# A change to a kernel

A Trainium2 kernel in raw Bass for eight cores. Each change is traced through the code before it is run; then its result is given, and at the end why.

## The inputs

From the reference program:

~~~python
D_MODEL = 1024
BATCH = 8
SEQ = 4096
DEPTH = 2
D_MIX = D_MODEL
D_A = D_MIX // 2
D_B = D_MIX - D_A
CHUNK = 128
H_A = 4
HD_A = D_A // H_A
H_B = 4
HD_B = D_B // H_B
CONV_W = 31
D_FF = 4 * D_MODEL
IN_COLS = 2 * D_A + 2 * D_B
EPS = 1e-6
def setup_inputs(seed: int = 0) -> dict:
    key = jax.random.key(seed)
    ks = jax.random.split(key, 20)
    f32 = jnp.float32
    nrm = lambda k, shape, scale: jax.random.normal(k, shape, f32) * scale
    return {
        "x": jax.random.normal(ks[0], (BATCH, SEQ, D_MODEL), f32),
        "norm1_g": 1.0 + nrm(ks[1], (DEPTH, D_MODEL), 0.05),
        "w_in": nrm(ks[2], (DEPTH, D_MODEL, IN_COLS), D_MODEL ** -0.5),
        "sgu_ln_g": 1.0 + nrm(ks[3], (DEPTH, D_A), 0.05),
        "sgu_ln_b": nrm(ks[4], (DEPTH, D_A), 0.02),
        "sgu_w": nrm(ks[5], (DEPTH, H_A, CHUNK, CHUNK), CHUNK ** -0.5),
        "sgu_b": 1.0 + nrm(ks[6], (DEPTH, H_A, CHUNK), 0.1),
        "conv_w": nrm(ks[7], (DEPTH, CONV_W, D_B), CONV_W ** -0.5),
        "conv_b": nrm(ks[8], (DEPTH, D_B), 0.02),
        "conv_ln_g": 1.0 + nrm(ks[9], (DEPTH, D_B), 0.05),
        "conv_ln_b": nrm(ks[10], (DEPTH, D_B), 0.02),
        "w_out": nrm(ks[11], (DEPTH, D_MIX, D_MODEL), D_MIX ** -0.5),
        "norm2_g": 1.0 + nrm(ks[12], (DEPTH, D_MODEL), 0.05),
        "w_ff1": nrm(ks[13], (DEPTH, D_MODEL, D_FF), D_MODEL ** -0.5),
        "w_ff2": nrm(ks[14], (DEPTH, D_FF, D_MODEL), D_FF ** -0.5),
        "final_g": 1.0 + nrm(ks[15], (D_MODEL,), 0.05),
    }
~~~

## The kernel

This version passes the check below. Parts that the changes do not touch are left out, as marked.

~~~python
import numpy as np
from contextlib import ExitStack
import concourse.bass as bass
import concourse.mybir as mybir
from concourse.bass_utils import run_bass_kernel_spmd
F32 = mybir.dt.float32
BF16 = mybir.dt.bfloat16
AF = mybir.ActivationFunctionType
ALU = mybir.AluOpType
AX = mybir.AxisListType
D = 1024
T = 4096
TB = 1024
NB = T // TB
DFF = 4096
EPS = 1e-6
NSLOT = 8
KW = 31
PH = 4
NM = TB // PH
NQ = (KW - 1 + PH - 1) // PH + 1
HALO = NQ - 1
NS = NQ * PH
O_G1, O_G2, O_GF, O_SLG, O_SLB, O_CB, O_CG, O_CBE = 0, 16, 32, 40, 48, 56, 88, 120
NPV = 152
T_WS, T_BIAS, T_TAP = 0, 1024, 2048
NPT = 2048 + 32 * NS
LI = 2
SLOTS = 8
FILLS = [("wi", 2), ("wi", 3), ("wi", 1), ("wi", 0)] + [("tap", g) for g in range(4)] + [("wo", 0), ("wo", 1)]
SEVEN = FILLS[:]
# ... lines 32 to 35 left out
KEPT_NO = {f: k for k, f in enumerate(FILLS)}
V_BANK = (0, 1, 3, 1, 0, 1, 4, 5)
MEAN_BANK = (2, 0, 3, 3)
VAR_BANK = (2, 6)
U_BANK = ((2, 3), (3, 7), (7, 6), (0, 1))
SGU_BANK = ((1, 5), (4, 2), (5, 3), (2, 5))
OUT_BANK = (4, 0, 7, 6, 2, 1, 3)
def seven(i, q):
    return i >= LI and q in (1, 2)
def fills_of(i):
    return SEVEN if i >= LI else FILLS
ALL_FILLS = [(i, f) for i in range(LI * NB) for f in fills_of(i)]
PLACE = {key: n for n, key in enumerate(ALL_FILLS)}
def slot_of(i, *fill):
    return PLACE[(i, fill)] % SLOTS
def done_with(i, fill):
    kind = fill[0]
    if kind == "wi":
        return {2: ("proj", i, 1, 3), 3: ("proj", i, 1, 3), 1: ("v", i, 7), 0: ("u", i, 3, 1)}[fill[1]]
    if kind == "tap":
        return ("conv", i, fill[1])
    if kind == "wo":
        return ("wout", i, 1, 4 * fill[1] + 3)
    if kind in ("w1", "s"):
        return ("product", "p3", i, fill[1], 3) if seven(i, fill[1]) else ("ff1", i, fill[1], 1, 4 * fill[2] + 3)
    return ("ff2", i, fill[1], 1, 4 * fill[2] + 3)
def fill_before(i, *fill):
    n = PLACE[(i, fill)] - SLOTS
    return ALL_FILLS[n] if n >= 0 else None
def slot_before(i, *fill):
    prior = fill_before(i, *fill)
    return done_with(*prior) if prior else None
def following(na, nb):
    out = [[] for _ in range(na)]
    ia = ib = 0
    while ia < na or ib < nb:
        if ib >= nb or (ia < na and ia * nb <= ib * na):
            ia += 1
        else:
            out[ia - 1].append(ib)
            ib += 1
    return out
class Counts:
    def __init__(self, nc, stack, known):
        self.nc, self.stack, self.known = nc, stack, known
        self.handle, self.value, self.now = {}, {}, {}
    def sem(self, kind):
        if kind not in self.handle:
            self.handle[kind] = self.stack.enter_context(self.nc.semaphore("s_" + kind))
        return self.handle[kind]
    def tick(self, kind, *key, by=1):
        self.value[kind] = self.value.get(kind, 0) + by
        self.now[(kind,) + key] = self.value[kind]
        return self.sem(kind), by
    def dma(self, kind, *key):
        return self.tick(kind, *key, by=16)
class Waits:
    def __init__(self, engine, counts):
        self.engine, self.counts, self.seen = engine, counts, {}
    def wait_ge(self, kind, *key):
        v = self.counts.known.get((kind,) + key)
        if v is None:
            assert not self.counts.known, (kind,) + key
            return
        if self.seen.get(kind, 0) < v:
            self.engine.wait_ge(self.counts.sem(kind), v)
            self.seen[kind] = v
def build_once(known):
    nc = bass.Bass("TRN2", target_bir_lowering=False)
    xT = nc.dram_tensor("xT", [D, T], F32, kind="ExternalInput").ap()
    w_in = nc.dram_tensor("w_in", [2 * D, 2048], F32, kind="ExternalInput").ap()
    w_out = nc.dram_tensor("w_out", [2 * D, D], F32, kind="ExternalInput").ap()
    w_ff1 = nc.dram_tensor("w_ff1", [2 * D, DFF], F32, kind="ExternalInput").ap()
    w_ff2 = nc.dram_tensor("w_ff2", [2 * DFF, D], F32, kind="ExternalInput").ap()
    pv_d = nc.dram_tensor("pv", [128, NPV], F32, kind="ExternalInput").ap()
    pt_d = nc.dram_tensor("pt", [128, NPT], F32, kind="ExternalInput").ap()
    outT = nc.dram_tensor("outT", [D, T], F32, kind="ExternalOutput").ap()
    tapd = nc.dram_tensor("tapd", [8, 128, 4096], BF16, kind="Internal").ap()
    spd = nc.dram_tensor("spd", [4, PH, 128, NM], BF16, kind="Internal").ap()
    gad = nc.dram_tensor("gad", [4, PH, 128, NM], BF16, kind="Internal").ap()
    wbd = nc.dram_tensor("wbd", [LI, len(FILLS), 128, 4096], BF16, kind="Internal").ap()
    ssd = nc.dram_tensor("ssd", [LI, 4, 2, 128, 4096], BF16, kind="Internal").ap()
    st = ExitStack()
    C = Counts(nc, st, known)
    def sb(name, shape, dt):
        return st.enter_context(nc.sbuf_tensor(name, shape, dt))
    X = sb("X", [128, 8, TB], F32)
    H = sb("H", [128, 8, TB], BF16)
    MIX = sb("MIX", [128, 8, TB], BF16)
    U = sb("U", [128, 4, TB], BF16)
    VN = sb("VN", [128, 8, 512], BF16)
    Fb = sb("F", [128, 2, 8, 512], BF16)
    GP = sb("GP", [128, 4, PH, HALO + NM], BF16)
    TAIL = sb("TAIL", [128, 2, 4, PH, HALO], BF16)
    SIG = sb("SIG", [128, 2, 512], F32)
    RT = sb("RT", [128, 2, 512], F32)
    SQ = sb("SQ", [128, 2, 1024], BF16)
    CS = sb("CS", [128, 2, NM], BF16)
    NSD = sb("NSD", [128, 2, 512], F32)
    W = sb("W", [128, SLOTS, 8, 512], BF16)
    TP8 = sb("TP8", [128, 32, 128], BF16)
    NSF = sb("NSF", [128, 512], F32)
    PV = sb("PV", [128, NPV], F32)
    TAPS = sb("TAPS", [128, 32, NS], BF16)
    MASK = sb("MASK", [128, 32], BF16)
    WM = sb("WM", [128, 8, 128], BF16)
    ADD = sb("ADD", [128, 8, 128], F32)
    ONESB = sb("ONESB", [128, 128], BF16)
    SEL = sb("SEL", [128, 128], BF16)
    ONESJ = sb("ONESJ", [128, 128], BF16)
    NEGJ = sb("NEGJ", [128, 128], BF16)
    CBS = sb("CBS", [128, 8], F32)
    CBC = sb("CBC", [128, 32], F32)
    ST = sb("ST", [128, 8, 6], F32)
    MV = sb("MV", [128, 8, 2], F32)
    SDV = sb("SDV", [128, 8], F32)
    RV = sb("RV", [128, 8], F32)
    EPSC = sb("EPSC", [128, 1], F32)
    WARM = sb("WARM", [128, 1], F32)
    PSA = st.enter_context(nc.psum_tensor("ps", [128, 4096], F32))
    def bank(b, n=1):
        return PSA[:, b * 512:(b + n) * 512]
# ... lines 158 to 162 left out
    PT = F_f32[:, 0:NPT]
    NJF = F_f32[:, NPT:NPT + 128]
    def gv(tc):
        return F_f32[:, tc * 512:(tc + 1) * 512]
    def cc_buf(gi):
        return (MIX_f32[:, 0:1024], MIX_f32[:, 1024:2048], SIGf, NSDf)[gi]
    def tsl(tt):
        return slice(tt * 512, (tt + 1) * 512)
    def chunks(ap):
        return ap.rearrange("p (c j m) -> p c j m", c=4, j=PH)
    def phases(ap):
        return ap.rearrange("p j (c m) -> p c j m", c=4)
    def mixv(kc, tt):
        return MIX[:, kc, :].rearrange("p (j m) -> p j m", j=PH)[:, :, tt * 128:(tt + 1) * 128]
    def pvc(off, i):
        return PV[:, off + i: off + i + 1]
    def xs(dc, tt):
        return X[:, dc, tsl(tt)]
    def ms(dc, tt):
        return MIX_f32[:, dc * 512:(dc + 1) * 512]
    def sqbuf(name, dc):
        return X2[:, dc, :] if name == "u" else VN[:, dc, :]
    def sqfirst(name):
        flat = (U if name == "u" else VN)[:].rearrange("p a b -> p (a b)")
        return flat[:, 0:1024].bitcast(F32)
    SQ_F32 = SQ[:].rearrange("p a b -> p (a b)").bitcast(F32)
    def sqpart(name, dc):
        return sqfirst(name) if dc == 0 else SQ_F32[:, (dc % 2) * 512:(dc % 2) * 512 + 512]
    def half(slot, k):
        return W[:, slot, 4 * k:4 * k + 4, :].rearrange("p a b -> p (a b)")
    VNf = VN[:].rearrange("p a b -> p (a b)")
    GPf = GP[:].rearrange("p a b c -> p (a b c)")
    def product(name):
        return (VNf[:, 0:2048], VNf[:, 2048:4096], GPf[:, 0:2048], GPf[:, 2048:4096])[name - 1]
    def part(name, j):
        return {"p1": SQ_F32[:, (j % 2) * 512:(j % 2) * 512 + 512], "u2": SIG[:, j % 2, :], "u3": RT[:, j % 2, :],
                "rc": NSD[:, j % 2, :]}[name]
    def f_event(i, q, tt, hc):
        return ("fa" if seven(i, q) and (tt or hc >= 4) else "f", i, q, tt, hc)
    def added(i, n, tt):
        return tt == 1 if n == "n2" else n == "nf" or i % LI > 0
    NADD = 4
    def tapflat(slot):
        return W[:, slot, :, :].rearrange("p a b -> p (a b)")
    def mean_ap(gi):
        return RT[:, gi // 2, (gi % 2) * NM:(gi % 2 + 1) * NM]
    relu_slots = [SIG[:, 0, :], SIG[:, 1, :], RT[:, 0, :], RT[:, 1, :]]
    NL = LI * NB
    def place(i):
        return i // LI, i % LI
    def is_last(i):
        return i % LI == LI - 1
    def has_more(i):
        return is_last(i) and i + 1 < NL
    def carry_of(i):
        if i == 0:
            return []
        if i % LI:
            return [("ss1", 1), ("h1", 8)]
        return [("fs", 1), ("fx", 10), ("xr", 8)]
    def expand(parts):
        return [(n, k) for n, c in parts for k in range(c)]
    def tensor_program():
        pe, on = nc.tensor, Waits(nc.tensor, C)
        emptied = {}
        turn = {"banks": [0, 1, 2, 3, 4, 5], "k": 0}
        def set_banks(banks):
            turn["banks"], turn["k"] = banks, 0
        def next_bank():
            b = turn["banks"][turn["k"] % len(turn["banks"])]
            turn["k"] += 1
            return b
        def claim(b, *by):
            if b in emptied:
                on.wait_ge(*emptied[b])
            emptied[b] = by
        def weights_in(i, *fill):
            if i == 0 and fill[0] == "wi" and fill[1] >= 2:
                return
            if fill[0] == "tap":
                if i >= LI:
                    on.wait_ge("tapld%d" % fill[1], i)
                return
            on.wait_ge("w%d" % slot_of(i, *fill), i, fill)
        def norm_sum(i, n, tt, buf):
            b = 6 + tt
            claim(b, "ln", i, n, tt)
            first = NADD if added(i, n, tt) else 0
            for dc in range(first, 8):
                if dc == first and first:
                    on.wait_ge("sqadd", i, n, tt, NADD)
                else:
                    on.wait_ge("sq", i, n, tt, dc)
                mm = pe.matmul(bank(b), lhsT=ONESB[:], rhs=sqbuf(buf, dc), start=(dc == first), stop=(dc == 7))
            mm.then_inc(*C.tick("ss", i, n, tt))
        def gated(i, tt, gi):
            sv, sg = slot_of(i, "wi", 2), slot_of(i, "wi", 3)
            weights_in(i, "wi", 2)
            weights_in(i, "wi", 3)
# ... lines 262 to 274 left out
        def gated_first(tt):
            sv, sg = slot_of(0, "wi", 2), slot_of(0, "wi", 3)
            for gi in range(3):
                proj_banks[(0, tt, gi)] = (2 * gi, 2 * gi + 1)
# ... lines 279 to 289 left out
        def v_mm(i, tc):
            s = slot_of(i, "wi", 1)
            weights_in(i, "wi", 1)
            b = V_BANK[tc]
            claim(b, "gv", i, tc)
            for dc in range(8):
                on.wait_ge("h", i, "n1", tc // 4, dc)
                mm = pe.matmul(bank(b), lhsT=H[:, dc, tc * 128:(tc + 1) * 128], rhs=W[:, s, dc, :],
                               start=(dc == 0), stop=(dc == 7))
            mm.then_inc(*C.tick("v", i, tc))
        def u_mm(i, cc, tt):
            s = slot_of(i, "wi", 0)
            weights_in(i, "wi", 0)
            b = U_BANK[cc][tt]
            claim(b, "ug", i, cc, tt)
            for dc in range(8):
                mm = pe.matmul(bank(b), lhsT=W[:, s, dc, cc * 128:(cc + 1) * 128], rhs=H[:, dc, tsl(tt)],
                               start=(dc == 0), stop=(dc == 7))
            mm.then_inc(*C.tick("u", i, cc, tt))
        def conv_mm(i, gi):
            l = i % LI
            tapf = tapflat(slot_of(i, "tap", gi))
            weights_in(i, "tap", gi)
            on.wait_ge("spread%d" % gi, i)
            on.wait_ge("halo", i)
            b0 = 4 + 2 * (gi % 2)
            for a in range(PH):
# ... lines 317 to 319 left out
                if i < LI:
                    on.wait_ge("taps", i, gi, a)
                    on.wait_ge("tap8", i, gi)
                o = bank(b)[:, (a % 2) * NM:(a % 2 + 1) * NM]
# ... lines 324 to 328 left out
        def conv_mean(i, gi):
            b = MEAN_BANK[gi]
            claim(b, "cmean", i, gi)
            on.wait_ge("csum", i, gi)
            pe.matmul(bank(b)[:, 0:NM], lhsT=NEGJ[:], rhs=CS[:, gi % 2, :], start=True,
                      stop=True).then_inc(*C.tick("mean", i, gi))
        def conv_var(i, pair):
            b = VAR_BANK[pair]
            claim(b, "cln", i, pair)
            for k in range(2):
                on.wait_ge("csq", i, 2 * pair + k)
                for a in range(PH):
                    mm = pe.matmul(bank(b)[:, k * NM:(k + 1) * NM], lhsT=ONESJ[:],
                                   rhs=SQ[:, k, a * NM:(a + 1) * NM], start=(a == 0), stop=(a == PH - 1))
            mm.then_inc(*C.tick("var", i, pair))
        def sgu_mm(i, h, cg):
            l = i % LI
            b = SGU_BANK[h][cg]
            claim(b, "sgu1", i, h, cg)
            for k in range(4):
                tc = cg * 4 + k
                on.wait_ge("vn", i, tc)
                mm = pe.matmul(bank(b)[:, k * 128:(k + 1) * 128], lhsT=VN[:, tc, h * 128:(h + 1) * 128],
                               rhs=WM[:, l * 4 + h, :], start=True, stop=True)
            mm.then_inc(*C.tick("sgu", i, h, cg))
        def wout_mm(i, tt, dco, b, kcs):
            s = slot_of(i, "wo", dco // 4)
            weights_in(i, "wo", dco // 4)
            for kc in kcs:
# ... lines 358 to 366 left out
        def wout_whole(i, tt, dco):
            b = next_bank()
            claim(b, "xo", i, tt, dco)
            wout_mm(i, tt, dco, b, range(8))
        def ff1_mm(i, q, tt, hc):
            s = slot_of(i, "w1", q, hc // 4)
            weights_in(i, "w1", q, hc // 4)
            b = next_bank()
            claim(b, "f", i, q, tt, hc)
            ff1_bank[(i, q, tt, hc)] = b
            for dc in range(8):
                on.wait_ge("h", i, "n2", tt, dc)
                mm = pe.matmul(bank(b), lhsT=W[:, s, dc, (hc % 4) * 128:(hc % 4 + 1) * 128], rhs=H[:, dc, tsl(tt)],
                               start=(dc == 0), stop=(dc == 7))
            mm.then_inc(*C.tick("ff1", i, q, tt, hc))
        def seven_quarter(i, q):
            w = [slot_of(i, "w1", q, 0), slot_of(i, "w1", q, 1), slot_of(i, "s", q, 0), slot_of(i, "s", q, 1)]
            banks = [next_bank() for _ in range(6)]
            seven_bank[(i, q)] = banks
            def of(slot, k, j):
                return [W[:, slot, 4 * k + kc, j * 128:(j + 1) * 128] for kc in range(4)]
            def tile(k, tt):
                return [H[:, 4 * k + kc, tsl(tt)] for kc in range(4)]
            def summed(name):
                return [product(name)[:, kc * 512:(kc + 1) * 512] for kc in range(4)]
            def multiply(kind, j, b, lhs, rhs, start):
                for kc in range(4):
                    mm = pe.matmul(bank(b), lhsT=lhs[kc], rhs=rhs[kc], start=start and kc == 0,
                                   stop=kc == 3, skip_group_check=True)
                mm.then_inc(*C.tick("product", kind, i, q, j))
            def p1(j):
                claim(banks[3 * (j % 2)], "f", i, q, 0, j)
                multiply("p1", j, banks[3 * (j % 2)], of(w[0], 0, j), tile(0, 0), True)
            def p6(j):
                claim(banks[3 * (j % 2) + 1], "combined", "c21", i, q, j)
                multiply("p6", j, banks[3 * (j % 2) + 1], of(w[2], 1, j), summed(2), True)
            def p5(j):
                claim(banks[3 * (j % 2) + 2], "combined", "c12", i, q, j)
                multiply("p5", j, banks[3 * (j % 2) + 2], of(w[2], 0, j), summed(1), True)
            def p2(j):
                on.wait_ge("p1c", i, q, j)
                multiply("p2", j, banks[3 * (j % 2)], of(w[0], 1, j), tile(1, 0), False)
            def p7(j):
                on.wait_ge("combined", "u2", i, q, j)
                multiply("p7", j, banks[3 * (j % 2) + 1], of(w[3], 0, j), summed(3), False)
            def p4(j):
                on.wait_ge("combined", "u3", i, q, j)
                multiply("p4", j, banks[3 * (j % 2) + 1], of(w[1], 1, j), summed(4), False)
            def p3(j):
                on.wait_ge("combined", "c22", i, q, j)
                multiply("p3", j, banks[3 * (j % 2) + 2], of(w[3], 1, j), tile(1, 1), False)
# ... lines 418 to 445 left out
        def ff2_part(i, q, tt, dco, b, hcs, first, final):
            s = slot_of(i, "w2", q, dco // 4)
            weights_in(i, "w2", q, dco // 4)
            for hc in hcs:
                on.wait_ge(*f_event(i, q, tt, hc))
                mm = pe.matmul(bank(b), lhsT=W[:, s, hc, (dco % 4) * 128:(dco % 4 + 1) * 128], rhs=Fb[:, tt, hc, :],
                               start=first and hc == hcs[0], stop=final and hc == hcs[-1])
            if final:
                mm.then_inc(*C.tick("ff2", i, q, tt, dco))
                ff2_bank[(i, q, tt, dco)] = b
        def ff2_mm(i, q, tt, dco):
            b = next_bank()
            claim(b, "xf", i, q, tt, dco)
            ff2_part(i, q, tt, dco, b, (0, 1, 2, 4, 5, 6, 3, 7) if seven(i, q) else range(8), True, True)
# ... lines 460 to 569 left out
    def side_of(i):
        if not is_last(i):
            return expand([("none", 1), ("ss0", 1), ("h0", 8)])
        return expand([("none", 1), ("fs", 1), ("fx", 10)] + ([("sq1", 8), ("ss1", 1)] if has_more(i) else []))
    def scalar_program():
        act, on = nc.scalar, Waits(nc.scalar, C)
# ... lines 576 to 616 left out
        def rstd(i, n, tt, ns, free=None):
            on.wait_ge("eps")
            on.wait_ge("ss", i, n, tt)
            if free is not None:
                on.wait_ge(*free)
            if prev["seven"]:
                on.wait_ge("f", *prev["seven"], 0, 3)
            act.activation(out=ns, in_=bank(6 + tt), func=AF.Ln, bias=EPSC[:], scale=1.0 / D).then_inc(*C.tick("ln", i, n, tt))
            on.wait_ge("ln", i, n, tt)
            act.activation(out=ns, in_=ns, func=AF.Exp, scale=-0.5).then_inc(*C.tick("rstd", i, n, tt))
        def rstd1(i, tt):
            rstd(i, "n1", tt, NSD[:, tt, :], ("h", i - 1, "n2", tt, 7) if i else None)
        def rstdf(i, tt):
            free = ("fin", i, 0, 7) if tt else (("fin", i - LI, 1, 7) if i >= LI else None)
            rstd(i, "nf", tt, NSF[:], free)
        def warm(func):
            act.activation(out=WARM[:], in_=EPSC[:], func=func)
        def tanh(i, tt, gi):
            on.wait_ge("proj", i, tt, gi)
            if tt == 0 and gi < 2 and i > 0:
                on.wait_ge("f", i - 1, 3, 1, 7)
            elif tt or gi >= 2:
                on.wait_ge("glu", i, *((tt, gi - 2) if gi >= 2 else (0, gi + 2)))
            act.activation(out=SIG[:, gi % 2, :], in_=bank(proj_banks.get((i, tt, gi), (0, 0))[1]), func=AF.Sigmoid
                           ).then_inc(*C.tick("tanh", i, tt, gi))
        def v_gelu(i, tc):
            on.wait_ge("v", i, tc)
            if i == 0:
                on.wait_ge("add")
                on.wait_ge("wm")
                on.wait_ge("tapcast")
            elif tc == 0:
                on.wait_ge("ff2", i - 1, 3, 1, 7)
            act.activation(out=gv(tc), in_=bank(V_BANK[tc]), func=AF.Gelu).then_inc(*C.tick("gv", i, tc))
        def u_gelu(i, cc, tt):
            on.wait_ge("u", i, cc, tt)
            if cc == 0:
                on.wait_ge("ss", i, "n1", 1)
            act.activation(out=U[:, cc, tsl(tt)], in_=bank(U_BANK[cc][tt]),
                           func=AF.Gelu).then_inc(*C.tick("ug", i, cc, tt))
        def conv_mean(i, gi):
            on.wait_ge("mean", i, gi)
            if i > 0 and gi == 0:
                on.wait_ge("f", i - 1, 3, 1, 7)
            act.activation(out=mean_ap(gi), in_=bank(MEAN_BANK[gi])[:, 0:NM],
                           func=AF.Identity).then_inc(*C.tick("cmean", i, gi))
        def conv_sq(i, gi):
            on.wait_ge("evac", i, gi)
            if gi >= 2:
                on.wait_ge("var", i, 0)
            elif i > 0:
                on.wait_ge("sgu2", i - 1, 3, 1)
            act.activation(out=SQ[:, gi % 2, :], in_=cc_buf(gi), func=AF.Square).then_inc(*C.tick("csq", i, gi))
        def ln_conv(i, p):
            on.wait_ge("eps")
            on.wait_ge("var", i, p)
            on.wait_ge("evac", i, 2 * p + 1)
            act.activation(out=RT[:, p, :], in_=bank(VAR_BANK[p]), func=AF.Ln, bias=EPSC[:],
                           scale=1.0 / 128.0).then_inc(*C.tick("cln", i, p))
            on.wait_ge("cln", i, p)
            act.activation(out=RT[:, p, :], in_=RT[:, p, :], func=AF.Exp, scale=-0.5).then_inc(*C.tick("crstd", i, p))
        def ln_v(i, p):
            ts = slice(4 * p, 4 * p + 4)
            on.wait_ge("vstat", i, 4 * p + 3)
            act.activation(out=SDV[:, ts], in_=MV[:, ts, 1], func=AF.Ln, bias=EPSC[:],
                           scale=1.0).then_inc(*C.tick("vln", i, p))
            on.wait_ge("vln", i, p)
            if i > 0:
                on.wait_ge("vn", i - 1, 4 * p + 3)
            act.activation(out=RV[:, ts], in_=SDV[:, ts], func=AF.Exp, scale=-0.5).then_inc(*C.tick("vrstd", i, p))
        def silu(i, gi):
            l = i % LI
            on.wait_ge("cnorm", i, gi)
            on.wait_ge("tail", i, gi)
            cc = cc_buf(gi)
            for a in range(PH):
                k = (l * 4 + gi) * 4 + a
                s = act.activation(out=GP[:, gi, a, HALO:HALO + NM], in_=cc[:, a * NM:(a + 1) * NM], func=AF.Silu,
                                   bias=pvc(O_CBE, k), scale=pvc(O_CG, k))
            s.then_inc(*C.tick("silu", i, gi))
# ... lines 697 to 711 left out
        def relu_square(i, q, name, j, tt, hc):
            v = part(name, j)
            act.activation(out=v, in_=v, func=AF.Relu).then_inc(*C.tick("relua", i, q, tt, hc))
            on.wait_ge("relua", i, q, tt, hc)
            on.wait_ge("ff2", i, q - 1, tt, 7)
            act.activation(out=Fb[:, tt, hc, :], in_=v, func=AF.Square).then_inc(*C.tick("fa", i, q, tt, hc))
# ... lines 718 to 748 left out
        def n2_rstd(i, tt):
            rstd(i, "n2", tt, NSD[:, tt, :], ("silu", i, 3))
# ... lines 751 to 852 left out
    def vector_program():
        dve, on = nc.vector, Waits(nc.vector, C)
# ... lines 855 to 867 left out
        def sq_add(i, n, tt, k, buf):
            if not added(i, n, tt):
                return
            on.wait_ge("sq", i, n, tt, k)
            if k > 1:
                on.wait_ge("sqadd", i, n, tt, k - 1)
            out = sqbuf(buf, NADD) if k == NADD else sqfirst(buf)
            dve.tensor_tensor(out=out, in0=sqfirst(buf), in1=sqpart(buf, k),
                              op=ALU.add).then_inc(*C.tick("sqadd", i, n, tt, k))
        def final_x(i, tt, dc):
            on.wait_ge("rstd", i, "nf", tt)
            on.wait_ge("sq", i, "nf", tt, dc)
            on.wait_ge("xf", i, 3, tt, dc)
            dve.scalar_tensor_tensor(out=xs(dc, tt), in0=xs(dc, tt), scalar=pvc(O_GF, dc), in1=NSF[:], op0=ALU.mult,
                                     op1=ALU.mult).then_inc(*C.tick("fin", i, tt, dc))
        def final_step(i, tt, k):
            if k % 5 < 4:
                final_x(i, tt, (k // 5) * 4 + k % 5)
        def gate(i, tt, gi):
            on.wait_ge("tanh", i, tt, gi)
            if i and not is_last(i):
                on.wait_ge("h", i, "n1", 1, 7)
            if i and is_last(i):
                on.wait_ge("wout", i - 1, 1, 7)
            dve.tensor_tensor(out=phases(mixv(4 + gi, tt)), in0=chunks(SIG[:, gi % 2, :]),
                              in1=chunks(bank(proj_banks.get((i, tt, gi), (0, 0))[0])), op=ALU.mult).then_inc(*C.tick("glu", i, tt, gi))
        def taps(i, k):
            l, gi, a = i % LI, k // 5, k % 5 - 1
            if a < 0:
# ... lines 897 to 903 left out
                return
            before = slot_before(i, "tap", gi)
            if before is not None:
                on.wait_ge(*before)
                on.wait_ge("ws%d" % slot_of(i, "tap", gi), *fill_before(i, "tap", gi))
            lg = l * 4 + gi
            out = tapflat(slot_of(i, "tap", gi))[:, a * 1024:(a + 1) * 1024].rearrange("p (q c s) -> p q c s", c=32, s=PH)
            dve.tensor_tensor(out=out, in0=TAPS[:, lg * 4 + a, 0:32].rearrange("p (q s) -> p q s", s=PH).unsqueeze(2)
                              .to_broadcast([128, 8, 32, PH]),
                              in1=MASK[:].unsqueeze(1).unsqueeze(3).to_broadcast([128, 8, 32, PH]),
                              op=ALU.mult).then_inc(*C.tick("taps", i, gi, a))
        def cast_taps():
            on.wait_ge("pv", 0)
            on.wait_ge("jones")
            on.wait_ge("ptap", 0)
            dve.tensor_scalar(out=NJF, in0=ONESJ[:], scalar1=-1.0 / 128, scalar2=None,
                              op0=ALU.mult).then_inc(*C.tick("njf"))
            dve.tensor_copy(out=TAPS[:].rearrange("p a s -> p (a s)"),
                            in_=PT[:, T_TAP:T_TAP + 32 * NS]).then_inc(*C.tick("tapcast"))
            dve.tensor_reduce(out=CBS[:], in_=PV[:, O_CB:O_CB + 32].rearrange("p (g a) -> p g a", a=PH), op=ALU.add,
                              axis=AX.X).then_inc(*C.tick("cbs"))
# ... lines 925 to 937 left out
        def conv_red(i, gi):
            l, b0 = i % LI, 4 + 2 * (gi % 2)
            on.wait_ge("conv", i, gi)
            if gi >= 2:
                on.wait_ge("mean", i, gi - 2)
            elif i > 0:
                on.wait_ge("mean", i - 1, gi + 2)
            dve.tensor_reduce(out=CS[:, gi % 2, :], in_=bank(b0, 2).rearrange("p (a m) -> p m a", a=PH), op=ALU.add,
                              axis=AX.X).then_inc(*C.tick("csum", i, gi))
            dve.tensor_copy(out=TAIL[:, l, gi], in_=GP[:, gi, :, NM:NM + HALO]).then_inc(*C.tick("tail", i, gi))
# ... lines 948 to 967 left out
        def conv_norm(i, gi):
            on.wait_ge("crstd", i, gi // 2)
            on.wait_ge("csq", i, gi)
            c3 = cc_buf(gi).rearrange("p (a m) -> p a m", a=PH)
            rs = mean_ap(gi).unsqueeze(1).to_broadcast([128, PH, NM])
            dve.tensor_tensor(out=c3, in0=c3, in1=rs, op=ALU.mult).then_inc(*C.tick("cnorm", i, gi))
        def v_stat(i, tc):
            on.wait_ge("gv", i, tc)
            if i > 0:
                on.wait_ge("vln", i - 1, tc // 4)
            dve.bn_stats(out=ST[:, tc, :], in_=gv(tc)).then_inc(*C.tick("vst", i, tc))
            on.wait_ge("vst", i, tc)
            dve.bn_aggr(out=MV[:, tc, :], in_=ST[:, tc, :]).then_inc(*C.tick("vstat", i, tc))
# ... lines 981 to 1014 left out
        def wout_add(i, tt, dco):
            on.wait_ge("wout", i, tt, dco)
            if i % LI == 0:
                on.wait_ge("x%d%d" % (tt, dco), i)
            else:
                on.wait_ge("sq", i, "n1", tt, dco)
            dve.tensor_tensor(out=chunks(xs(dco, tt)), in1=chunks(xs(dco, tt)),
                              in0=bank(wout_bank.get((i, tt, dco), 0)).rearrange("p (j c m) -> p c j m", j=PH, c=4),
                              op=ALU.add).then_inc(*C.tick("xo", i, tt, dco))
        def ff1_mul(i, q, tt, hc):
            on.wait_ge("relu", i, q, tt, hc)
            if q:
                on.wait_ge("ff2", i, q - 1, tt, 7)
            else:
                on.wait_ge("vn", i, 7)
            dve.tensor_tensor(out=Fb[:, tt, hc, :], in0=bank(ff1_bank.get((i, q, tt, hc), 0)),
                              in1=relu_slots[(q * 16 + tt * 8 + hc) % 4], op=ALU.mult).then_inc(*C.tick("f", i, q, tt, hc))
        def weight_sum(i, q, k):
            s0, s1 = slot_of(i, "w1", q, 0), slot_of(i, "w1", q, 1)
            on.wait_ge("w%d" % s0, i, ("w1", q, 0))
            on.wait_ge("w%d" % s1, i, ("w1", q, 1))
# ... lines 1036 to 1058 left out
            def quarter(k, tt):
                return H[:, 4 * k:4 * k + 4, tsl(tt)]
            def v(name):
                return product(name).rearrange("p (a b) -> p a b", a=4)
# ... lines 1063 to 1065 left out
        def seven_add(kind, i, q, j, b, add, out):
            dve.tensor_tensor(out=out, in0=bank(seven_bank.get((i, q), [0] * 6)[3 * (j % 2) + b]), in1=add,
                              op=ALU.add).then_inc(*C.tick("combined", kind, i, q, j))
# ... lines 1069 to 1104 left out
        def ff2_add(i, q, tt, dco):
            on.wait_ge("ff2", i, q, tt, dco)
            if q == 0:
                on.wait_ge("sq", i, "n2", tt, dco)
                on.wait_ge("h", i, "n2", tt, dco)
            else:
                on.wait_ge("xf", i, q - 1, tt, dco)
            dve.tensor_tensor(out=xs(dco, tt), in0=bank(ff2_bank.get((i, q, tt, dco), 0)), in1=xs(dco, tt),
                              op=ALU.add).then_inc(*C.tick("xf", i, q, tt, dco))
# ... lines 1114 to 1121 left out
        for k in range(10):
            taps(0, k)
        for i in range(NL):
            nb, l = place(i)
            more, last = has_more(i), is_last(i)
            on.wait_ge("tailzero")
            for gi in range(4):
                if i > 0:
                    on.wait_ge("conv", i - 1, gi)
                    on.wait_ge("gout%d" % gi, i - 1)
                if i >= LI:
                    on.wait_ge("tail", i - LI, gi)
            if i > LI:
                on.wait_ge("product", "p3", i - 1, 2, 3)
            elif i > 0:
                on.wait_ge("st1", i - 1, 2)
            dve.tensor_copy(out=GP[:, :, :, 0:HALO], in_=TAIL[:, l]).then_inc(*C.tick("halo", i))
            carry = expand(carry_of(i))
            fol = following(4, len(carry))
            for gi in range(4):
                gate(i, 0, gi)
                if i == 0 and gi == 3:
                    for dc in range(8):
                        norm_h(0, "n1", 1, dc, xs)
                for k in fol[gi]:
                    what, dc = carry[k]
                    if what == "h1":
                        norm_h(i, "n1", 1, dc, xs)
                    elif what == "fx":
                        final_step(i - 1, 1, dc)
            if nb == 0 and i:
                for k in range(5):
                    taps(i, k)
            extra = (list(range(5, 15)) if i else list(range(10, 15))) if nb == 0 else []
            fol = following(11, len(extra))
            stage = [0, -1, 1, -1, -1, 2, -1, -1, 3, -1, -1]
            for k in range(11):
                if stage[k] >= 0:
                    gate(i, 1, stage[k])
                for j in fol[k]:
                    taps(i, extra[j])
            if i == 0:
                late_consts()
            conv_red(i, 0)
            v_stat(i, 0)
            conv_evac(i, 0)
            if nb == 0:
                for k in range(15, 17):
                    taps(i, k)
            v_stat(i, 1)
            conv_red(i, 1)
            conv_evac(i, 1)
            if nb == 0:
                for k in range(17, 20):
                    taps(i, k)
            v_stat(i, 2)
            conv_red(i, 2)
            v_stat(i, 3)
            conv_evac(i, 2)
            conv_norm(i, 0)
            conv_norm(i, 1)
            conv_red(i, 3)
            for tc in range(4):
                v_norm(i, tc)
            conv_evac(i, 3)
            for tc in range(4, 8):
                v_stat(i, tc)
            sgu(i, 0, 0)
            sgu(i, 1, 0)
            conv_norm(i, 2)
            conv_norm(i, 3)
            sgu(i, 2, 0)
            sgu(i, 3, 0)
            for tc in range(4, 8):
                v_norm(i, tc)
            for h in range(4):
                sgu(i, h, 1)
            for dco in range(8):
                wout_add(i, 0, dco)
                if 2 <= dco <= NADD + 1:
                    sq_add(i, "n2", 0, dco - 1, "v")
            for dco in range(8):
                wout_add(i, 1, dco)
                if 2 <= dco <= NADD + 1:
                    sq_add(i, "n2", 1, dco - 1, "u")
                if 2 <= dco <= 5:
                    norm_h(i, "n2", 0, 2 * dco - 4, xs)
                    norm_h(i, "n2", 0, 2 * dco - 3, xs)
            for q in range(3):
                fol = following(8, 9)
                if seven(i, q):
                    seven_sums(i, q)
                for hc in range(0 if seven(i, q) else 8):
                    ff1_mul(i, q, 0, hc)
                    if q == 0:
                        for k in fol[hc]:
                            if k:
                                norm_h(i, "n2", 1, k - 1, xs)
                for hc in range(0 if seven(i, q) else 8):
                    ff1_mul(i, q, 1, hc)
                    if q in (1, 2) and hc % 2:
                        weight_sum(i, q, hc // 2 + 1)
                for k in range(16):
                    if q == 0 and seven(i, 1) and k in (2, 5, 8, 11):
                        tile_sum(i, k // 3 + 1)
                    ff2_add(i, q, k // 8, k % 8)
                    if more and q == 2 and 2 <= k <= 2 * NADD and k % 2 == 0:
                        sq_add(i + 1, "n1", 0, k // 2, "u")
            for hc in range(8):
                ff1_mul(i, 3, 0, hc)
            for dco in range(8):
                ff2_add(i, 3, 0, dco)
                if more:
                    norm_h(i + 1, "n1", 0, dco, ms)
                if 2 <= dco <= NADD + 1:
                    if last:
                        sq_add(i, "nf", 0, dco - 1, "v")
                    else:
                        sq_add(i + 1, "n1", 0, dco - 1, "u")
            side = side_of(i)
            fol = following(8, len(side))
            for hc in range(8):
                ff1_mul(i, 3, 1, hc)
                for j in fol[hc]:
                    what, k = side[j]
                    if what == "fx":
                        final_step(i, 0, k)
                    elif what == "h0":
                        norm_h(i + 1, "n1", 0, k, xs)
                    elif what == "sq1" and 1 <= k <= NADD:
                        sq_add(i + 1, "n1", 1, k, "u")
            for dco in range(8):
                ff2_add(i, 3, 1, dco)
                if more:
                    norm_h(i + 1, "n1", 1, dco, ms)
                if 2 <= dco <= NADD + 1:
                    if last:
                        sq_add(i, "nf", 1, dco - 1, "v")
                    else:
                        sq_add(i + 1, "n1", 1, dco - 1, "u")
        for k in range(10):
            final_step(NL - 1, 1, k)
    def pool_program():
        gp, on = nc.gpsimd, Waits(nc.gpsimd, C)
        src_of = {
            "wi": lambda l, f: w_in[l * D:(l + 1) * D, f[1] * 512:(f[1] + 1) * 512],
            "wo": lambda l, f: w_out[l * D:(l + 1) * D, f[1] * 512:(f[1] + 1) * 512],
            "w1": lambda l, f: w_ff1[l * D:(l + 1) * D, f[1] * 1024 + f[2] * 512:f[1] * 1024 + f[2] * 512 + 512],
            "w2": lambda l, f: w_ff2[l * DFF + f[1] * 1024:l * DFF + (f[1] + 1) * 1024, f[2] * 512:(f[2] + 1) * 512],
        }
        def masks():
            gp.memset(MASK[:], 1.0).then_inc(*C.tick("mz", 0))
            on.wait_ge("mz", 0)
            gp.affine_select(out=MASK[:], in_=MASK[:], pattern=[[-PH, 32]], compare_op=ALU.is_ge, fill=0.0, base=0,
                             channel_multiplier=1).then_inc(*C.tick("mz", 1))
            on.wait_ge("mz", 1)
            gp.affine_select(out=MASK[:], in_=MASK[:], pattern=[[PH, 32]], compare_op=ALU.is_ge, fill=0.0, base=PH - 1,
                             channel_multiplier=-1).then_inc(*C.tick("mask"))
            gp.memset(TAIL[:], 0.0).then_inc(*C.tick("tailzero"))
        def consts():
            on.wait_ge("pt", 0)
            on.wait_ge("mask")
            on.wait_ge("tailzero")
            for j in range(PH):
                rows = slice(32 * j, 32 * j + 32)
                if j:
                    on.wait_ge("wmq", j - 1)
                w = gp.affine_select(out=WM[rows].rearrange("p a (j m) -> p a j m", j=PH),
                                     in_=PT[rows, T_WS:T_WS + 1024].rearrange("p (a j m) -> p a j m", a=8, j=PH),
                                     pattern=[[0, 8], [1, PH], [PH, 32]], compare_op=ALU.is_ge, fill=0.0, base=-j,
                                     channel_multiplier=-PH)
                w.then_inc(*(C.tick("wmq", j) if j < PH - 1 else C.tick("wm")))
        gp.memset(SEL[:], 0.0).then_inc(*C.tick("sz"))
        on.wait_ge("sz")
        gp.affine_select(out=SEL[:].rearrange("p (c j) -> p c j", j=PH), in_=SEL[:].rearrange("p (c j) -> p c j", j=PH),
                         pattern=[[0, 32], [1, PH]], compare_op=ALU.not_equal, fill=1.0, base=0,
                         channel_multiplier=-1).then_inc(*C.tick("sel"))
        for i in range(NL):
            l = i % LI
            for fill in fills_of(i):
                if fill[0] == "tap":
                    continue
                s = slot_of(i, *fill)
                if i == 0 and fill == ("wi", 2):
                    masks()
                    on.wait_ge("x06", 0)
                    for kc in range(8):
                        gp.dma_start(out=W[:, s:s + 2, kc, :],
                                     in_=w_in[kc * 128:(kc + 1) * 128, 1024:2048].rearrange("p (a c) -> p a c", a=2)).then_inc(*C.dma("wk%d" % kc, 0))
                    on.wait_ge("x17", 0)
                if i == 0 and fill[0] == "wi" and fill[1] >= 2:
                    continue
                before = slot_before(i, *fill)
                if before is not None:
                    on.wait_ge(*before)
                if fill == ("wo", 0):
                    on.wait_ge("spread3", i)
                elif fill == ("w1", 0, 1):
                    on.wait_ge("gather3", i)
                prior = fill_before(i, *fill)
                if prior and prior[0] < LI and prior[1][0] != "tap":
                    on.wait_ge("ws%d" % s, *prior)
                    if prior[1][0] == "w1" and prior[1][1] in (1, 2):
                        on.wait_ge("sums", prior[0], prior[1][1], 4)
                if fill[0] == "s":
                    on.wait_ge("st%d" % fill[2], l, fill[1])
                    gp.dma_start(out=tapflat(s), in_=ssd[l, fill[1], fill[2]]).then_inc(*C.dma("w%d" % s, i, fill))
                    continue
                if i >= LI:
                    on.wait_ge("ws%d" % slot_of(l, *fill), l, fill)
                    gp.dma_start(out=tapflat(s), in_=wbd[l, KEPT_NO[fill]]).then_inc(*C.dma("w%d" % s, i, fill))
                    continue
                src = src_of[fill[0]](l, fill).rearrange("(kc p) c -> p kc c", p=128)
                gp.dma_start(out=W[:, s, :, :], in_=src).then_inc(*C.dma("w%d" % s, i, fill))
                if i == 0 and fill == ("wi", 0):
                    consts()
    def sync_program():
        sp, on = nc.sync, Waits(nc.sync, C)
        def x_load(i, tt, dc):
            nb = i // LI
            if i > 0:
                on.wait_ge("out%d%d" % (tt, dc // 4), i - 1)
            t0 = nb * TB + tt * 512
            sp.dma_start(out=xs(dc, tt), in_=xT[dc * 128:(dc + 1) * 128, t0:t0 + 512]).then_inc(*C.dma("x%d%d" % (tt, dc), i))
        def x_ahead(i, tt, dc):
            nb = i // LI
            t0 = nb * TB + tt * 512
            if tt == 0:
                on.wait_ge("wout", i - 1, 1, 7)
            else:
                on.wait_ge("h", i, "n1", 0, dc)
            sp.dma_start(out=ms(dc, tt), in_=xT[dc * 128:(dc + 1) * 128, t0:t0 + 512]).then_inc(*C.dma("xm%d" % dc, i, tt))
        def spread_out(i, gi):
            on.wait_ge("glu", i, 1, gi)
            sp.dma_start(out=spd[gi].rearrange("a (c j) m -> (a c) (j m)", j=PH),
                         in_=MIX[:, 4 + gi, :]).then_inc(*C.dma("sout%d" % gi, i))
        def spread_in(i, gi):
            on.wait_ge("sout%d" % gi, i)
            if i > 0:
                on.wait_ge("gout%d" % gi, i - 1)
                on.wait_ge("conv", i - 1, gi)
                if i <= LI:
                    on.wait_ge("st1", i - 1, 2)
                else:
                    on.wait_ge("product", "p3", i - 1, 2, 3)
            sp.dma_start(out=GP[:, gi, :, HALO:HALO + NM],
                         in_=spd[gi].rearrange("a p m -> p a m")).then_inc(*C.dma("spread%d" % gi, i))
        def gather_out(i, gi):
            on.wait_ge("silu", i, gi)
            sp.dma_start(out=gad[gi].rearrange("a p m -> p a m"),
                         in_=GP[:, gi, :, HALO:HALO + NM]).then_inc(*C.dma("gout%d" % gi, i))
        def gather_in(i, gi):
            on.wait_ge("gout%d" % gi, i)
            sp.dma_start(out=MIX[:, 4 + gi, :],
                         in_=gad[gi].rearrange("a (c j) m -> (a c) (j m)", j=PH)).then_inc(*C.dma("gather%d" % gi, i))
        def keep(i, *fill):
            s = slot_of(i, *fill)
            if i == 0 and fill[0] == "wi" and fill[1] >= 2:
                for kc in range(8):
                    on.wait_ge("wk%d" % kc, 0)
            else:
                on.wait_ge("w%d" % s, i, fill)
            sp.dma_start(out=wbd[i, KEPT_NO[fill]], in_=tapflat(s)).then_inc(*C.dma("ws%d" % s, i, fill))
        def keep_sums(i, q):
            on.wait_ge("sums", i, q, 2)
            sp.dma_start(out=ssd[i, q, 0], in_=VNf[:, 0:4096]).then_inc(*C.dma("st0", i, q))
            on.wait_ge("sums", i, q, 4)
            sp.dma_start(out=ssd[i, q, 1], in_=GPf[:, 0:4096]).then_inc(*C.dma("st1", i, q))
        def out_store(i, tt, hf):
            nb = i // LI
            c0 = nb * TB + tt * 512
            on.wait_ge("fin", i, tt, hf * 4 + 3)
            dst = outT.rearrange("(dc p) t -> p dc t", p=128)[:, hf * 4:hf * 4 + 4, c0:c0 + 512]
            sp.dma_start(out=dst, in_=X[:, hf * 4:hf * 4 + 4, tsl(tt)]).then_inc(*C.dma("out%d%d" % (tt, hf), i))
        sp.dma_start(out=PV[:], in_=pv_d).then_inc(*C.dma("pv", 0))
        for dc in range(8):
            x_load(0, 0, dc)
        sp.dma_start(out=PT[:, T_TAP:], in_=pt_d[:, T_TAP:]).then_inc(*C.dma("ptap", 0))
        on.wait_ge("wk2", 0)
        for dc in range(8):
            x_load(0, 1, dc)
        sp.dma_start(out=PT[:, 0:T_TAP], in_=pt_d[:, 0:T_TAP]).then_inc(*C.dma("pt", 0))
        for i in range(NL):
            more = has_more(i)
            if i >= LI:
                for gi in range(4):
                    on.wait_ge(*slot_before(i, "tap", gi))
                    on.wait_ge("tapst%d" % gi, i % LI)
                    s = slot_of(i, "tap", gi)
                    sp.dma_start(out=tapflat(s), in_=tapd[(i % LI) * 4 + gi]).then_inc(*C.dma("tapld%d" % gi, i))
            if i >= LI and i % LI == 0:
                for hf in range(2):
                    out_store(i - 1, 1, hf)
                for dc in range(8):
                    x_load(i, 0, dc)
            for gi in range(4):
                spread_out(i, gi)
                if gi:
                    spread_in(i, gi - 1)
            spread_in(i, 3)
            for gi in range(4):
                if i < LI:
                    on.wait_ge("taps", i, gi, PH - 1)
                    sp.dma_start(out=tapd[(i % LI) * 4 + gi],
                                 in_=tapflat(slot_of(i, "tap", gi))).then_inc(*C.dma("tapst%d" % gi, i))
            if i >= LI and i % LI == 0:
                for dc in range(8):
                    x_load(i, 1, dc)
            if i < LI:
                for cg in (2, 3, 1, 0):
                    keep(i, "wi", cg)
            gather_out(i, 0)
            gather_out(i, 1)
            gather_in(i, 0)
            gather_in(i, 1)
            gather_out(i, 2)
            gather_out(i, 3)
            gather_in(i, 2)
            gather_in(i, 3)
            if i < LI:
                keep(i, "wo", 0)
                keep(i, "wo", 1)
                for q in range(4):
                    for k in range(2):
                        keep(i, "w1", q, k)
                    for k in range(2):
                        keep(i, "w2", q, k)
                    if q in (1, 2):
                        keep_sums(i, q)
                    if q == 0 and more:
                        for dc in range(8):
                            x_ahead(i + 1, 0, dc)
            if more:
                if i >= LI:
                    for dc in range(8):
                        x_ahead(i + 1, 0, dc)
                for dc in range(8):
                    x_ahead(i + 1, 1, dc)
            if is_last(i):
                for hf in range(2):
                    out_store(i, 0, hf)
        for hf in range(2):
            out_store(NL - 1, 1, hf)
        for tt in range(2):
            for hf in range(2):
                on.wait_ge("out%d%d" % (tt, hf), NL - 1)
    proj_banks, wout_bank, ff1_bank, ff2_bank, seven_bank = {}, {}, {}, {}, {}
    with nc.allow_low_precision(reason="sums of four f32 values, rounded once to the matmul's bf16"):
        tensor_program()
        scalar_program()
        vector_program()
        pool_program()
        sync_program()
    st.close()
    return nc, C.now
def build_program():
    _, counts = build_once({})
    nc, _ = build_once(counts)
    return nc
def prep_shared(inp):
    f = lambda a: np.ascontiguousarray(np.asarray(a, dtype=np.float32))
    pv = np.zeros((128, NPV), np.float32)
    pv[:, O_G1:O_G1 + 16] = f(inp["norm1_g"]).reshape(2, 8, 128).transpose(2, 0, 1).reshape(128, 16)
    pv[:, O_G2:O_G2 + 16] = f(inp["norm2_g"]).reshape(2, 8, 128).transpose(2, 0, 1).reshape(128, 16)
    pv[:, O_GF:O_GF + 8] = f(inp["final_g"]).reshape(8, 128).T
    pv[:, O_SLG:O_SLG + 8] = f(inp["sgu_ln_g"]).reshape(8, 128).T
    pv[:, O_SLB:O_SLB + 8] = f(inp["sgu_ln_b"]).reshape(8, 128).T
    def phase(a):
        return np.repeat(f(a).reshape(32, 32).T, PH, axis=0)
    pv[:, O_CB:O_CB + 32] = phase(inp["conv_b"])
    pv[:, O_CG:O_CG + 32] = phase(inp["conv_ln_g"])
    pv[:, O_CBE:O_CBE + 32] = phase(inp["conv_ln_b"])
    pt = np.zeros((128, NPT), np.float32)
    order = np.arange(128).reshape(32, PH).T.reshape(128)
    pt[:, T_WS:T_WS + 1024] = f(inp["sgu_w"])[:, :, order][:, :, :, order].transpose(3, 0, 1, 2).reshape(128, 1024)
    pt[:, T_BIAS:T_BIAS + 1024] = np.broadcast_to(f(inp["sgu_b"])[:, :, order].reshape(1, 1024), (128, 1024))
    cw = f(inp["conv_w"]).reshape(2, KW, 16, 32)
    tp = np.zeros((32, PH, 2, 16, NS), np.float32)
    for j in range(PH):
        tp[:, j, :, :, j:j + KW] = cw[:, ::-1].transpose(3, 0, 2, 1)
    pt[:, T_TAP:] = tp.reshape(128, 32 * NS)
    return {
        "w_in": f(inp["w_in"]).reshape(2 * D, 2048),
        "w_out": f(inp["w_out"]).reshape(2 * D, D),
        "w_ff1": f(inp["w_ff1"]).reshape(2 * D, DFF),
        "w_ff2": f(inp["w_ff2"]).reshape(2 * DFF, D),
        "pv": pv,
        "pt": pt,
    }
_CACHE = {}
def kernel(**inputs):
    x = np.asarray(inputs["x"], dtype=np.float32)
    B = x.shape[0]
    shared = prep_shared(inputs)
    if "prog" not in _CACHE:
        _CACHE["prog"] = build_program()
    nc = _CACHE["prog"]
    in_maps = []
    for b in range(B):
        m = dict(shared)
        m["xT"] = np.ascontiguousarray(x[b].reshape(T // 128, 32, PH, D).transpose(3, 0, 2, 1).reshape(D, T))
        in_maps.append(m)
    res = run_bass_kernel_spmd(nc, in_maps, core_ids=list(range(B)))
    out = np.empty((B, T, D), np.float32)
    for b in range(B):
        o = np.asarray(res.results[b]["outT"]).reshape(D, T // 128, PH, 32)
        out[b] = o.transpose(1, 3, 2, 0).reshape(T, D)
    return out
~~~

## The check

Each version is built for the chip and then run in the instruction-level simulator with its race detector on. The run must end, and the outputs must be finite and agree with the reference within bounds. A version can fail by a data race, a semaphore race, a deadlock, NaN or inf, wrong values, a read of memory that it has not written, or a refusal by the build. The simulator fills memory that was never written with NaN and refuses most reads of bytes that still belong to an earlier tile.

## Change 1, to the kernel above

~~~diff
--- before.py
+++ after.py
@@ -1319,6 +1319,8 @@
                 elif fill == ("w1", 0, 1):
                     on.wait_ge("gather3", i)
                 prior = fill_before(i, *fill)
+                if prior and prior[0] < LI and prior[1][0] == "tap":
+                    on.wait_ge("tapst%d" % prior[1][1], prior[0])
                 if prior and prior[0] < LI and prior[1][0] != "tap":
                     on.wait_ge("ws%d" % s, *prior)
                     if prior[1][0] == "w1" and prior[1][1] in (1, 2):
@@ -1382,6 +1384,10 @@
             else:
                 on.wait_ge("w%d" % s, i, fill)
             sp.dma_start(out=wbd[i, KEPT_NO[fill]], in_=tapflat(s)).then_inc(*C.dma("ws%d" % s, i, fill))
+        def keep_taps(i, gi):
+            on.wait_ge("taps", i, gi, PH - 1)
+            sp.dma_start(out=tapd[(i % LI) * 4 + gi],
+                         in_=tapflat(slot_of(i, "tap", gi))).then_inc(*C.dma("tapst%d" % gi, i))
         def keep_sums(i, q):
             on.wait_ge("sums", i, q, 2)
             sp.dma_start(out=ssd[i, q, 0], in_=VNf[:, 0:4096]).then_inc(*C.dma("st0", i, q))
@@ -1419,11 +1425,6 @@
                 if gi:
                     spread_in(i, gi - 1)
             spread_in(i, 3)
-            for gi in range(4):
-                if i < LI:
-                    on.wait_ge("taps", i, gi, PH - 1)
-                    sp.dma_start(out=tapd[(i % LI) * 4 + gi],
-                                 in_=tapflat(slot_of(i, "tap", gi))).then_inc(*C.dma("tapst%d" % gi, i))
             if i >= LI and i % LI == 0:
                 for dc in range(8):
                     x_load(i, 1, dc)
@@ -1439,6 +1440,8 @@
             gather_in(i, 2)
             gather_in(i, 3)
             if i < LI:
+                for gi in range(0, 4):
+                    keep_taps(i, gi)
                 keep(i, "wo", 0)
                 keep(i, "wo", 1)
                 for q in range(4):
~~~

### Trace

1. The hunks, in order.
   - Pool: a fill whose predecessor in its slot is a tap of pass 0 or 1 now waits on `tapst%d` before its DMA into `W`.
   - Sync: new `keep_taps(i, gi)`, which waits for `taps`, stores `W[:, slot]` (128 x 4096 bf16) into `tapd[(i % LI) * 4 + gi]` and increments `tapst%d` by 16.
   - Sync: the block that made the same store after `spread_in(i, 3)` goes, with its wait `("taps", i, gi, PH - 1)`.
   - Sync: `keep_taps` runs for gi 0 to 3 after `gather_in(i, 3)` and before `keep(i, "wo", 0)`, under `i < LI`.

2. Slots. `FILLS` prints ten entries: wi2, wi3, wi1, wi0, tap0..3, wo0, wo1; lines 32 to 35, which add the rest, are left out. The keys that `keep` uses (w1 and w2, four quarters, two halves) give 16 more, so 26 per pass for i < 2. For i = 0, n = 4..7 are tap0..3 in slots 4..7. The next users are n = 12..15. For i = 1 the taps are n = 30..33, slots 6, 7, 0, 1, and the next users are n = 38..41. In each case the successor sits at position 12..15 of the same pass, beyond wo1, so it is a weight fill by the pool queue whatever the hidden order of w1 and w2.

3. Does the new pool wait name an existing count? `on.wait_ge("tapst%d" % prior[1][1], prior[0])` for n = 12 has prior `(0, ("tap", 0))`, so key `("tapst0", 0)`. `C.dma("tapst%d" % gi, i)` records `("tapst0", 0)` as 16 and `("tapst0", 1)` as 32. Keys match on the second build; on the first, `known` is empty and the wait returns. For passes 2 and up, `prior[0] < LI` is false, and the fills at the head of pass 2 follow n = 44..51, which are not taps.

4. Can a late store read a slot already refilled? In pass 0, tap0's store reads slot 4 and is now issued after the gathers. The next writer of slot 4 after the DVE's `taps` is the pool fill n = 12, which now waits for `conv` through `slot_before` and for `tapst0` >= 16. The Trainium skill's DMA page states that only the full 16 means all data has landed, and that full count is what is waited for. The same holds for slots 5, 6, 7 (n = 13, 14, 15) and for pass 1 at 32. The added line is before both the `s` branch and the `i >= LI` branch, so no fill escapes it. Closed.

5. Is the store's source written first? `keep_taps` waits `taps(i, gi, 3)`. `taps` writes `a * 1024:(a + 1) * 1024` for a = 0..3 with one increment each on one counter, so the value at a = 3 covers all 4096 columns. `tap8` belongs to `TP8` by its name; its lines are left out, but the store only reads `W`. The `taps` writes of pass 1 wait for `slot_before` and `ws` of n = 22..25, untouched here.

6. Does the removed wait on `taps` protect anything else on sync? What followed it was `x_load(i, 1, dc)` for i >= LI (not those passes), the wi keeps, which wait for their own `w` or `wk` counts, and the gathers, which wait for `silu`. None touches a tap slot. The wi keeps read slots 0..3 in pass 0 and 2..5 in pass 1, while the pass 1 tap slots are 6, 7, 0, 1. No dependence is lost.

7. Is there a cycle: pool waiting on `tapst`, sync stuck before it? Pool in pass 0: wo0 waits `ws0` of wi2 and `spread3`; wo1 waits `ws1`; the next two fills follow wi1 and wi0 in slots 2 and 3; `("w1", 0, 1)` waits `gather3`; then n = 12 waits `tapst0`. Sync in pass 0: spreads, wi keeps, gathers, `keep_taps`, then `keep wo0`. The gathers need `silu(0, 3)`, which needs `cnorm`, the conv and taps, all fed by wi fills, `spread` and DVE work; the printed chain needs no fill at n >= 12. `keep_taps` itself waits only for DVE `taps`. So sync reaches the store without pool's n = 12, and pool moves on. `gather3` is issued before `keep_taps`, so that wait is also met.

8. Pass 1: pool must finish pass 0 before its wi fills; that needs `tapst` at 16, issued in sync's pass 0. DVE `taps(1, ...)` needs the `ws` of n = 22..25, kept at the end of sync's pass 0, before `spread_out(1, 0)`. `keep_taps(1, gi)` then waits for `taps` already due before `conv(1, gi)`, which precedes `silu(1, 3)`. Pool's n = 38 waits for 32. No back edge.

9. Could `tapst0` >= 16 be met by a mix of pass 0 and pass 1 stores? The DMA page of the Trainium skill warns about two DMAs in flight sharing one semaphore. Sync issues the pass 1 store after the keeps of pass 0; the keeps of n = 12..15 wait for `w` counts of fills that pool issues only after `tapst0..3` reached 16. The pass 0 store is therefore complete before the pass 1 store is issued. That ordering is now explicit, and the increments 16 and 32 cannot mix.

10. Readers of `tapd`: in pass 2 sync waits `tapst%d` at 16, in pass 3 at 32, then loads. By then the keeps of the pass 1 fills n = 38..41 have already implied 32. Rows 0..3 and 4..7 are written once each. `tapld` writes the slot after `slot_before`, unchanged; the slot's previous fill belongs to another kind, and its own waits are those of the unedited lines.

11. Operands: the store is the moved SBUF to DRAM DMA, same shape, dtype and queue, so no new legality question or space arises. The removed store had DMAs behind it whose waits might have implied its completion; step 4's explicit wait makes that unnecessary.

12. Weighing: the riskiest access is the pool fill at n = 12 over slot 4 while the delayed store still reads it, closed by the added `tapst` wait. The second risk, a cycle through `gather3`, does not form. No fault was followed to failure; the hidden lines leave a small doubt. The forecast is a pass.

Verdict before the run: it passes the check (chance of passing: 92 in 100).

### Result

The version passed the check.

## Why change 1 passed

A near version failed with a data race:

~~~text
RaceCondition: Single-core race (core 0)
WRITE(W) without proper synchronization with prior op READ(W) that updates s_tapst0 to 16, but this WRITE only waited on s_tapst0 >= 0. Both are SDMA packets (numbered per (queue, engine) ring, over the whole run, in the order their producers registered them): prior is packets on HWDGE queue of SP (qSPDynamicHW) engines 0,1,2,3,4,5,6,7,8,9,10,11,12,13,14,15 (#39 on engine 0); current is packets on SWDGE queue 0 (qPoolDynamic) engines 0,1,2,3,4,5,6,7,8,9,10,11,12,13,14,15 (#14 on engine 0): different DMA queues, and nothing but a waited semaphore orders packets across queues. Remedy: wait the e [cut]
[cut]
~~~

From that version to this one:

~~~diff
--- before.py
+++ after.py
@@ -1320,4 +1320,6 @@
                     on.wait_ge("gather3", i)
                 prior = fill_before(i, *fill)
+                if prior and prior[0] < LI and prior[1][0] == "tap":
+                    on.wait_ge("tapst%d" % prior[1][1], prior[0])
                 if prior and prior[0] < LI and prior[1][0] != "tap":
                     on.wait_ge("ws%d" % s, *prior)
~~~

The place most likely to break was the pool's refill of a tap slot while the delayed tap store still reads it. In pass 0 the taps sit at positions 4 to 7, so slots 4 to 7, and the fills at positions 12 to 15 reuse them. Those fills wait on `slot_before`, which for a tap is `("conv", i, gi)`. That orders the tensor engine's reads, not the store that `keep_taps` issues on the sync queue after the gathers.

The added pool line `on.wait_ge("tapst%d" % prior[1][1], prior[0])` closes it: 16 for pass 0, 32 for pass 1.

The near version lacks only those two lines, and its message names the pair: a WRITE of `W` on the pool's SWDGE queue against a prior READ of `W` on SP's HWDGE queue that takes `s_tapst0` to 16, where the write had waited for 0.

The rule is in the message (only a waited semaphore orders packets across queues) and on the Trainium skill's DMA page, where the full completion count is the ordering available. No cycle arises: `keep_taps` waits only for `taps`, and `gather3` is issued before it.

The trace in hindsight. The forecast was right, and step 4 decided it: the refill of slot 4 against the late store, closed by the added wait.

One step is false in its words. Step 3 says that for passes 2 and up `prior[0] < LI` is false. For the first four fills of pass 2 (n = 52 to 55) the prior fill is in pass 1, so that test is true; only `prior[1][0] == "tap"` keeps the new wait off them, as the end of the same sentence implies. The conclusion stands.

Steps 2, 3, 5, 6, 8 and 10 rest on 26 fills per pass in passes 0 and 1. Lines 32 to 35, which complete the list, are left out; the number is inferred from the `keep` calls. Step 7 also assumes that `("w1", 0, 1)` comes before n = 12, and step 10 that the last four fills of a pass are not taps.

The pass settles the cycle doubt of steps 7 and 8 for the simulator; no run on a chip is shown.

To carry over. When a DMA that reads a buffer slot is moved later on one queue, find the next writer of that slot on any other queue and check that it waits for that DMA's full completion count, or for that of a later DMA of the same queue on the same SDMA engines, not only for the compute engine that used the slot.
